# A change to a kernel

A Trainium2 kernel in Tile. Each change is traced through the code before it is run; then its result is given, and at the end why.

## The inputs

From the reference program:

~~~python
D_MODEL = 1024
BATCH = 1
SEQ = 512
DEPTH = 1
D_MIX = 2 * D_MODEL
D_ML = D_MIX // 2
N_ML_HEADS = 4
ML_HEAD_DIM = D_ML // N_ML_HEADS
QK_CONV = 4
ML_CHUNK = 128
D_CV = D_MIX - D_ML
CV_KERNEL = 31
N_IN = 2 * D_ML + D_ML + D_ML + 2 * N_ML_HEADS + 2 * D_CV
D_FF = ((8 * D_MODEL // 3 + 127) // 128) * 128
FFN_KERNEL = 3
N_MOD = 6
EPS = 1e-6
kernel_name = "hymba_style_mlstm_conformer_convffn_block"
_drawn_inputs = setup_inputs
def setup_inputs(seed: int = 0) -> dict:
    key = jax.random.key(seed)
    ks = jax.random.split(key, 24)
    def nrm(k, shape, scale):
        return jax.random.normal(k, shape, jnp.float32) * scale
    def gain(k, shape):
        return 1.0 + nrm(k, shape, 0.05)
    Ly = DEPTH
    fbias = jnp.linspace(3.0, 6.0, N_ML_HEADS, dtype=jnp.float32)[None, :] + nrm(ks[9], (Ly, N_ML_HEADS), 0.1)
    return {
        "x": nrm(ks[0], (BATCH, SEQ, D_MODEL), 1.0),
        "c": nrm(ks[1], (BATCH, D_MODEL), 1.0),
        "ada_w": nrm(ks[2], (Ly, D_MODEL, N_MOD * D_MODEL), 0.5 * D_MODEL ** -0.5),
        "ada_b": nrm(ks[3], (Ly, N_MOD * D_MODEL), 0.02),
        "mix_pre_g": gain(ks[4], (Ly, D_MODEL)),
        "mix_post_g": gain(ks[5], (Ly, D_MODEL)),
        "w_in": nrm(ks[6], (Ly, D_MODEL, N_IN), D_MODEL ** -0.5),
        "qk_conv_w": nrm(ks[7], (Ly, QK_CONV, 2 * D_ML), QK_CONV ** -0.5),
        "qk_conv_b": nrm(ks[8], (Ly, 2 * D_ML), 0.02),
        "igate_b": nrm(ks[10], (Ly, N_ML_HEADS), 0.1),
        "fgate_b": fbias,
        "ml_norm_g": gain(ks[11], (Ly, D_ML)),
        "cv_dw_w": nrm(ks[12], (Ly, CV_KERNEL, D_CV), CV_KERNEL ** -0.5),
        "cv_dw_b": nrm(ks[13], (Ly, D_CV), 0.02),
        "cv_ln_g": gain(ks[14], (Ly, D_CV)),
        "cv_ln_b": nrm(ks[15], (Ly, D_CV), 0.02),
        "w_out": nrm(ks[16], (Ly, D_MIX, D_MODEL), D_MIX ** -0.5),
        "ffn_pre_g": gain(ks[17], (Ly, D_MODEL)),
        "ffn_post_g": gain(ks[18], (Ly, D_MODEL)),
        "ffn_up": nrm(ks[19], (Ly, D_MODEL, 2 * D_FF), D_MODEL ** -0.5),
        "ffn_conv_w": nrm(ks[20], (Ly, FFN_KERNEL, 2 * D_FF), FFN_KERNEL ** -0.5),
        "ffn_conv_b": nrm(ks[21], (Ly, 2 * D_FF), 0.02),
        "ffn_down": nrm(ks[22], (Ly, D_FF, D_MODEL), D_FF ** -0.5),
    }
def setup_inputs(seed=0):
    import zlib
    import numpy as np
    out = dict(_drawn_inputs(seed))
    spreads = {}
    factors = {'mix_pre_g': 3.764,
     'mix_post_g': 3.507,
     'qk_conv_b': 64.0,
     'igate_b': 200.0,
     'ml_norm_g': 5.96,
     'cv_dw_b': 6.54,
     'cv_ln_g': 4.35,
     'cv_ln_b': 22.314,
     'ffn_pre_g': 3.004,
     'ffn_post_g': 3.99,
     'ffn_conv_b': 7.391}
    for name, (base, spread) in spreads.items():
        noise = np.random.default_rng([zlib.crc32(name.encode()), seed]).standard_normal(out[name].shape)
        drawn = base * np.exp(spread * noise) if base else spread * noise
        out[name] = __import__('jax').numpy.asarray(drawn.astype(out[name].dtype))
    for name, factor in factors.items():
        out[name] = (out[name] * factor).astype(out[name].dtype)
    return out
~~~

## The kernel

This version passes the check below. Parts that the changes do not touch are left out, as marked.

~~~python
from contextlib import ExitStack, contextmanager
import numpy as np
import concourse.bass as bass
import concourse.tile as tile
from concourse import mybir
from concourse._compat import with_exitstack
from concourse.masks import make_identity
F32 = mybir.dt.float32
F32R = mybir.dt.float32r
BF16 = mybir.dt.bfloat16
AF = mybir.ActivationFunctionType
ALU = mybir.AluOpType
PSUM = bass.MemoryType.PSUM
P = 128
D = 1024
T = 512
KT = D // P
NT = T // P
H = 4
DH = 256
DFF = 2816
NF = DFF // P
# ... lines 23 to 30 left out
RAWS = 2
VEC = {}
# ... lines 33 to 43 left out
def decoder_layer(ctx, tc, w_glu0, x, xT, c, adaT, vecs, w_glu, w_qko, w_v0, w_v, w_out, w_up, w_down, out):
    nc = tc.nc
    V, S, G, PE = nc.vector, nc.scalar, nc.gpsimd, nc.tensor
    const = ctx.enter_context(tc.tile_pool(name="const", bufs=1))
    slots = ctx.enter_context(tc.tile_pool(name="slots", bufs=SLOTS))
    wpool = ctx.enter_context(tc.tile_pool(name="wpool", bufs=WSLOTS))
    raws = ctx.enter_context(tc.tile_pool(name="raws", bufs=RAWS))
    upool = ctx.enter_context(tc.tile_pool(name="upool", bufs=1))
    dram = ctx.enter_context(tc.tile_pool(name="dram", bufs=1, space=bass.MemoryType.DRAM))
    adas = ctx.enter_context(tc.tile_pool(name="adas", bufs=ADAS))
    vpool = ctx.enter_context(tc.tile_pool(name="vpool", bufs=2))
    cvs = ctx.enter_context(tc.tile_pool(name="cvs", bufs=CVS))
    small = ctx.enter_context(tc.tile_pool(name="small", bufs=6))
    psum = ctx.enter_context(tc.tile_pool(name="psum", bufs=1, space=PSUM))
    @contextmanager
    def in_order():
# ... lines 60 to 64 left out
        for ins in traced[a:]:
            if ins.engine in (V.engine, S.engine, G.engine):
# ... lines 67 to 70 left out
    def slot(name, dt=F32):
        return slots.tile([P, T], dt, tag="t", name=name)
    def mmbank(name):
        return psum.tile([P, T], F32, tag="mm", bufs=4, name=name)
    def atbank(name):
        return psum.tile([P, T], F32, tag="at", bufs=2, name=name)
# ... lines 77 to 79 left out
    def cvbank(name):
        return cvpool[0].tile([P, T], F32, tag="cv", name=name)
    ident = const.tile([P, P], F32, name="ident")
    make_identity(nc, ident)
    ones = const.tile([P, P], F32, name="ones")
    V.memset(ones, 1.0)
    tri = const.tile([P, P], F32, name="tri")
    G.affine_select(out=tri, in_=ones, pattern=[[1, P]], compare_op=ALU.is_ge, fill=0.0, base=0, channel_multiplier=-1)
    cmask = const.tile([P, P], F32, name="cmask")
    V.memset(cmask, 0.0)
    G.affine_select(out=cmask, in_=cmask, pattern=[[1, P]], compare_op=ALU.is_ge, fill=1e30, base=0, channel_multiplier=-1)
    zero = const.tile([P, 1], F32, name="zero")
    V.memset(zero, 0.0)
    mhalf = const.tile([P, NT], F32, name="mhalf")
    V.memset(mhalf, -0.5)
    vec = const.tile([P, NVEC], F32, name="vec")
    cb = const.tile([P, D], F32, name="cb")
# ... lines 97 to 99 left out
    xn = [[slot(f"xn{tt}_{hf}") for hf in range(2)] for tt in range(NT)]
# ... lines 101 to 112 left out
    first_silu = const.tile([P, 1], F32, name="first_silu")
    S.activation(first_silu, zero, AF.Silu)
    mod = const.tile([P, 48], F32, name="mod")
# ... lines 116 to 128 left out
    def w_split(src, name, pool=None, tag="w", eng=None):
# ... lines 130 to 134 left out
        (eng or G).tensor_tensor(out=lo[:, :n], in0=src, in1=hi[:, :n].bitcast(F32), op=ALU.subtract)
        return hi, lo
    def w_load(view, name, pool=None, tag="w"):
        n = view.shape[1]
        r = raws.tile([P, 2048], F32, tag="raw", name=name)
# ... lines 140 to 145 left out
    def mm3(ps, a, b, start, stop):
        PE.matmul(ps, a[0], b[0], start=start, stop=False)
        PE.matmul(ps, a[0], b[1], start=False, stop=False)
        PE.matmul(ps, a[1], b[0], start=False, stop=stop)
    def colsum(acc, n, name):
        ps = atbank(name)
# ... lines 152 to 154 left out
    def bcast(col, n, name, bank=atbank):
        ps = bank(name)
# ... lines 157 to 159 left out
    def rms_bcast(ps, n, scale, name, bank=atbank):
# ... lines 161 to 164 left out
        G.tensor_tensor(out=r[:, :m], in0=t[:, :m], in1=mhalf[:, :m], op=ALU.pow)
# ... lines 166 to 170 left out
    def first_load(k):
        r = raws.tile([P, 2048], F32, tag="raw", name=f"ada{k}")
        for i in range(2):
            nc.sync.dma_start(r[:, i * D : (i + 1) * D], adaT[k][:, i * D : (i + 1) * D])
        first.append(r)
# ... lines 176 to 179 left out
    xjunks = [slot(f"xjunk{hf}") for hf in range(2)]
    TURNED = KT // 2
    def x_turn(tt, xs):
        dg = slot(f"dg{tt}")[:, :P]
# ... lines 184 to 187 left out
    xT_ps = [mmbank(f"xT{j}") for j in range(TURNED)]
    rb_ps = atbank("rb")
    last = None
    for tt in range(NT):
        if tt == 2:
            bp1 = const.tile([P, KT], F32, name="bp1")
            V.tensor_scalar(out=bp1, in0=vcols("ada_b", 0, 2 * KT).rearrange("p (j two) -> p j two", two=2)[:, :, 0], scalar1=1.0, scalar2=None,
                            op0=ALU.add)
            g32 = const.tile([P, KT], F32, name="g32")
# ... lines 197 to 200 left out
        if tt == 1:
            S.activation(cb, cps, AF.Silu)
            cspool.__exit__(None, None, None)
            cvpool.append(ctx.enter_context(tc.tile_pool(name="cvpool", bufs=2, space=PSUM)))
# ... lines 205 to 208 left out
        G.tensor_tensor(out=last[:, 1:], in0=last[:, :1], in1=mhalf[:, :1], op=ALU.pow)
    x_turn(NT - 1, last)
    rb = slot("rb_s")
    part = {}
    def ada_sum(k, i):
        if i == 0:
            part[k] = small.tile([P, 2], F32, tag="adap", name=f"adap{k}")
        junk = small.tile([P, D], BF16, tag="junk", bufs=1, name=f"junk{k}_{i}")
        V.scalar_tensor_tensor(out=junk, in0=first[k][:, i * D : (i + 1) * D], scalar=1.0, in1=cb, op0=ALU.mult, op1=ALU.mult,
                               accum_out=part[k][:, i : i + 1])
    for i in range(2):
        ada_sum(0, i)
    xr = [slot(f"xr{j}") for j in range(KT)]
# ... lines 222 to 226 left out
    def u_tiles(name):
        hi = upool.tile([P, KT, T], F32R, tag="uh", name=f"{name}h")
        lo = upool.tile([P, KT, T], F32R, tag="ul", name=f"{name}l")
        return hi, lo, [(hi[:, j, :], lo[:, j, :]) for j in range(KT)]
    _, _, u = u_tiles("u")
# ... lines 232 to 241 left out
    banks0 = [mmbank(f"glu{i}") if i < 4 else atbank(f"glu{i}") if i < 6 else cvbank(f"glu{i}") for i in range(G0)]
    def passes(wk, k, which):
        for a, b in ((0, 0), (1, 0), (0, 1)):
            for i in which:
                PE.matmul(banks0[i], blk(wk, i)[a], u[k][b], start=k == 0 and a == b, stop=False)
    for k in range(KT):
# ... lines 248 to 262 left out
        V.tensor_scalar(out=gs, in0=part[k][:, :1], scalar1=bp1[:, k : k + 1], scalar2=g32[:, k : k + 1], op0=ALU.add, op1=ALU.mult)
        V.tensor_scalar(out=sh, in0=part[k][:, 1:], scalar1=vcol("ada_b", 2 * k + 1), scalar2=None, op0=ALU.add)
# ... lines 265 to 300 left out
        else:
            for i, ps in enumerate(banks0):
                mm3(ps, blk(wk, i), u[k], False, k == KT - 1)
    opening.__exit__(None, None, None)
    for i, ps in enumerate(banks0):
# ... lines 306 to 310 left out
    def glu_gate(i):
        t = slot(f"gt{i}")
# ... lines 313 to 315 left out
    def proj(ps, pieces, off):
        for k in range(KT):
            mm3(ps, blk(pieces, off + k), u[k], k == 0, k == KT - 1)
    for i in range(G0 // 2):
        glu_gate(i)
    for i in range(G0 // 2, KT):
        glu_weights(i)
        for half in range(2):
            ps = mmbank(f"glu{i}_{half}")
# ... lines 325 to 327 left out
    cvw = const.tile([P, CK * KT], F32, name="cvw")
# ... lines 329 to 331 left out
    gz = const.tile([P, NT, 2 * H], F32, name="gz")
    GB = 2 * H
    def make_v(h):
        n = DH + (0 if h else GB)
        wv = []
        for q in range(0, KT, 4):
            r = raws.tile([P, 2048], F32, tag="raw", name=f"wv{h}_{q}")
# ... lines 339 to 343 left out
            else:
                wv += [tuple(w[:, :n] for w in w_split(r[:, i * n : (i + 1) * n], f"wv{h}_{q + i}")) for i in range(4)]
        dt = F32R if h in SPLIT else F32
        va = vpool.tile([P, 2 * T + 8], dt, tag="vh", name=f"v{h}").rearrange("p (c n) -> p c n", c=NT)
        V.tensor_copy(va[:, :, DH:], ones[:, None, :2].to_broadcast([P, NT, 2]))
        vs[h] = [va[:, cc, :] for cc in range(NT)]
        if h in SPLIT:
            vl = [slot(f"vl{h}_{i}", F32R) for i in range(2)]
            vl = [vl[cc // 2][:, (cc % 2) * DH : (cc % 2 + 1) * DH] for cc in range(NT)]
            vs[h] = [(va[:, cc, :], vl[cc]) for cc in range(NT)]
        banks = [mmbank(f"v{h}_{tt}") for tt in range(NT)]
        for tt, ps in enumerate(banks):
            ts = slice(tt * P, (tt + 1) * P)
            for k in range(KT):
                mm3(ps[:, :n], (u[k][0][:, ts], u[k][1][:, ts]), wv[k], k == 0, k == KT - 1)
            if h == 0:
                V.tensor_tensor(out=gz[:, tt, :], in0=ps[:, DH : DH + GB], in1=vcols("gate_b", 0, GB), op=ALU.add)
            S.activation(va[:, tt, :DH], ps[:, :DH], AF.Copy)
            if h in SPLIT:
                V.tensor_tensor(out=vl[tt], in0=ps[:, :DH], in1=va[:, tt, :DH].bitcast(F32), op=ALU.subtract)
            if tt > 1:
                yield
    def pair(z, hi, lo):
# ... lines 367 to 369 left out
    def conv4(ps, i, name):
        t = slot(f"{name}c")
        w = lambda tap: vcol("qk_conv_w", tap * 16 + i)
        S.activation(t, ps, AF.Identity, bias=vcol("qk_conv_b", i), scale=w(3))
# ... lines 374 to 377 left out
    ghalf = const.tile([P, KT], F32, name="ghalf")
# ... lines 379 to 383 left out
    def head_load(h):
        pieces = []
        for part in range(3):
            pieces += w_load(w_qko[3 * h + part], f"wqko{h}_{part}")
        heads[h] = (pieces, [], [], [])
    def head_proj(h, i):
        pieces, qs, ks, so = heads[h]
        ps = mmbank(f"qko{h}_{i}")
        proj(ps, pieces, i * KT)
        e = 2 * h + i % 2
        if i < 2:
            qs.append(conv4(ps, e, f"q{h}_{i}"))
        elif i < 4:
            ks.append(conv4(ps, 8 + e, f"k{h}_{i}"))
        else:
            t = slot(f"so{h}_{i}")
            S.activation(t, ps, AF.Tanh, scale=0.5)
            so.append(t)
# ... lines 402 to 404 left out
    def attention(h):
        _, qs, ks, so = heads[h]
# ... lines 407 to 409 left out
        for cc in range(NT):
            n = NS[cc]
            sp = atbank(f"s{h}_{cc}")
            for d in range(2):
                if two:
                    mm3(sp[:, :n], [z[:, cc * P : (cc + 1) * P] for z in ks[d]], [z[:, cc * P :] for z in qs[d]], d == 0, d == 1)
# ... lines 416 to 418 left out
            if two:
                E[h][cc] = pair(E[h][cc], *halves_e[cc])
# ... lines 421 to 424 left out
        hn = [slot(f"hn{h}_{i}") for i in range(2)]
        for tt in range(NT):
            o = atbank(f"o{h}_{tt}")
# ... lines 428 to 445 left out
        G.tensor_tensor(out=dm, in0=dm, in1=dm, op=ALU.mult)
        G.tensor_tensor(out=ssq, in0=ssq, in1=dm, op=ALU.add)
        G.tensor_tensor(out=fac, in0=ssq, in1=mhalf, op=ALU.pow)
# ... lines 449 to 452 left out
        for e in range(2):
            tp = atbank(f"hT{h}_{e}")
# ... lines 455 to 459 left out
            hi, lo = slot(f"hh{h}_{e}", F32R), slot(f"hl{h}_{e}", F32R)
# ... lines 461 to 464 left out
    for _ in make_v(0):
        pass
    def g16(name):
        return const.tile([P, NT, H], F32, name=name)
    fpre = gz[:, :, H : 2 * H]
    fa, fe, fu, fl, fr, lf = (g16(f"g_{i}") for i in ("fa", "fe", "fu", "fl", "fr", "lf"))
    S.activation(fa, fpre, AF.Abs)
    S.activation(fe, fa, AF.Exp, scale=-1.0)
    V.tensor_scalar(out=fu, in0=fe, scalar1=1.0, scalar2=None, op0=ALU.add)
    S.activation(fl, fu, AF.Ln)
    V.reciprocal(fr, fu)
    V.scalar_tensor_tensor(out=fa, in0=fu, scalar=-1.0, in1=fe, op0=ALU.add, op1=ALU.subtract)
    V.tensor_tensor(out=fr, in0=fr, in1=fa, op=ALU.mult)
    V.tensor_tensor(out=fl, in0=fl, in1=fr, op=ALU.subtract)
    V.scalar_tensor_tensor(out=lf, in0=fpre, scalar=0.0, in1=fl, op0=ALU.min, op1=ALU.subtract)
# ... lines 480 to 487 left out
    Ms = const.tile([P, T], F32R, name="Ms")
    V.memset(Ms.bitcast(F32), 0.0)
    rowsel = const.tile([P, H], F32R, name="rowsel")
    V.tensor_tensor(out=rowsel, in0=ident[:, :H], in1=ident[:, LOW : LOW + H], op=ALU.add)
    def make_E(h):
        mb = atbank(f"Mb{h}")
        PE.matmul(mb, rowsel[:, h : h + 1].to_broadcast([P, P]), Ms, start=True, stop=True)
        md = slot(f"Md{h}")
# ... lines 496 to 507 left out
    fps = atbank("fcum")
# ... lines 509 to 515 left out
    aps = atbank("aT")
    for tt in range(NT):
        PE.matmul(aps[:H, tt * P : (tt + 1) * P], ga[:, tt, :], ident, start=True, stop=True)
    Mr = slot("Mr")[:H, :]
# ... lines 520 to 523 left out
    mps = atbank("mtok")
# ... lines 525 to 534 left out
    gains = const.tile([P, 4 * KT], F32, name="gains")
    rows_d = [dram.tile([D], F32, tag=f"row{i}", name=f"row_d{i}") for i in range(4)]
    def send_rows(a, n, queue=nc.scalar):
        ps = mmbank(f"gT{a}") if a == KT else atbank(f"gT{a}")
        PE.transpose(ps[:n, :P], gains[:, a : a + n], ident)
        t = slot(f"gTs{a}")[:, :P]
# ... lines 541 to 543 left out
    def row(i, make, name, queue=nc.scalar):
        rows = make(name) if make is not cvtile else [make(f"{name}r{hf}") for hf in range(2)]
        for hf, r in enumerate(rows):
# ... lines 547 to 557 left out
    def token_factor(sq, name):
# ... lines 559 to 561 left out
        G.tensor_tensor(out=r, in0=t, in1=mhalf[:, :1], op=ALU.pow)
# ... lines 563 to 567 left out
    msq = const.tile([P, 2 * NT], F32, name="msq")
    def wo_rows(hf, g):
        return w_load(w_out[hf, g], f"wo{hf}_{g}")
    mixa = [mmbank(f"mixa{tt}") for tt in range(NT)]
    def mix_first(n):
# ... lines 573 to 575 left out
        for tt, ps in enumerate(mixa):
            mm3(ps, (hy[k][0][:, tok(tt)], hy[k][1][:, tok(tt)]), wo[0][n % 4], n == 0, n == 2 * KT - 1)
    ys = [None] * KT
    ysum = const.tile([P, T], F32, name="ysum")
    ysq = const.tile([P, T], F32, name="ysq")
    last_tap = [None]
    def cv_block(j, behind=None):
        tc.cur_priority += LATER
        cp = cvbank(f"cv{j}")
# ... lines 585 to 587 left out
        for d in range(1, SIDE + 1):
# ... lines 589 to 592 left out
            if side is not None:
                G.tensor_tensor(out=side[:, d:], in0=side[:, d:], in1=t[:, d:], op=ALU.add)
# ... lines 595 to 604 left out
        if side is not None:
            G.tensor_tensor(out=y, in0=y, in1=side, op=ALU.add)
        ys[j] = y
        if j:
# ... lines 609 to 613 left out
            if j > 1:
                G.tensor_tensor(out=ysq, in0=ysq, in1=dl, op=ALU.add)
            G.tensor_tensor(out=ysum, in0=mean_of, in1=y, op=ALU.add)
# ... lines 617 to 619 left out
    def norm_mean():
        tot = cvbank("ytot")
# ... lines 622 to 629 left out
    def norm_sums():
        yr.append(colsum(ysq, T, "ry_s"))
    def norm_rows():
        yb = rms_bcast(yr[0], T, 1.0 / D, "ry", cvbank)
        for j in range(KT):
            V.tensor_tensor(out=ys[j], in0=ys[j], in1=yb, op=ALU.mult)
            S.activation(ys[j], ys[j], AF.Silu, bias=vcol("cv_ln_b", j), scale=vcol("cv_ln_g", j))
            hi, lo = slot(f"yh{j}", F32R), slot(f"yl{j}", F32R)
# ... lines 638 to 640 left out
    for h in range(H - 1):
# ... lines 642 to 656 left out
        if h + 1 in SPLIT:
            for zs in heads[h + 1][1:3]:
                zs[:] = [pair(z, slot(f"qkh{h}", F32R), slot(f"qkl{h}", F32R)) for z in zs]
# ... lines 660 to 665 left out
        for _ in steps:
# ... lines 667 to 693 left out
    for _ in steps:
        pass
    spare.append(upool.tile([P, KT, T], F32, tag="ul", name="spare"))
# ... lines 697 to 703 left out
    mg = [slot(f"mg{tt}") for tt in range(NT)]
    x1 = [[slot(f"x1_{tt}_{hf}") for hf in range(2)] for tt in range(NT)]
# ... lines 706 to 710 left out
    for tt, ps in enumerate(mixa):
        V.tensor_tensor(out=mg[tt], in0=ps, in1=g1r[0], op=ALU.mult)
        sq_sum(ps, msq[:, 2 * tt : 2 * tt + 1], f"mixa{tt}")
    banks = [atbank(f"mixb{tt}") if tt < 2 else cvbank(f"mixb{tt}") for tt in range(NT)]
    for n_, k in enumerate(MIX[:KA]):
        if n_ % 4 == 0:
            wo = wo_rows(1, n_ // 4)
        for tt, ps in enumerate(banks):
            mm3(ps, (hy[k][0][:, tok(tt)], hy[k][1][:, tok(tt)]), wo[n_ % 4], n_ == 0, False)
# ... lines 720 to 723 left out
    HT = T // 2
    u2h = upool.tile([P, 2, KT, HT], F32R, tag="uh", name="u2h")
    u2l = upool.tile([P, 2, KT, HT], F32R, tag="ul", name="u2l")
    uns = {}
    def chain_sums(tt):
        ps = banks[tt]
# ... lines 730 to 734 left out
    def chain_x(tt, r):
        xsq = small.tile([P, 2], F32, tag="xsq", name=f"xsq{tt}")
        for hf, m in enumerate((mg[tt], uns[tt][1])):
            V.scalar_tensor_tensor(out=x1[tt][hf], in0=m, scalar=r, in1=x1[tt][hf], op0=ALU.mult, op1=ALU.add)
            sq_sum(x1[tt][hf], xsq[:, hf : hf + 1], f"x1_{tt}_{hf}")
        for hf, un in enumerate(uns[tt]):
            V.tensor_tensor(out=un, in0=x1[tt][hf], in1=gs2r[hf], op=ALU.mult)
        return token_factor(xsq, f"rf{tt}")
    def chain_u(tt, r):
        for hf, un in enumerate(uns[tt]):
            V.scalar_tensor_tensor(out=un, in0=un, scalar=r, in1=sh2r[hf], op0=ALU.mult, op1=ALU.add)
    turned = {}
    def turn_tile(tt):
        turned[tt] = [atbank(f"xT{tt}_{hf}") for hf in range(2)]
# ... lines 749 to 751 left out
    def turn_out(tt):
        for hf, tp in enumerate(turned[tt]):
            js = slice(NT * hf, NT * (hf + 1))
            part = tp.rearrange("p (j t) -> p j t", j=NT)
            hi, lo = (z[:, tt // 2, js, (tt % 2) * P : (tt % 2 + 1) * P] for z in (u2h, u2l))
            S.activation(hi, part, AF.Copy)
            last_lo[0] = V.tensor_tensor(out=lo, in0=part, in1=hi.bitcast(F32), op=ALU.subtract)
    def mix_last(tt, a, b):
        for n_, k in enumerate(MIX[KA:]):
            if a <= n_ < b:
                mm3(banks[tt], (hy[k][0][:, tok(tt)], hy[k][1][:, tok(tt)]), wo[n_], False, n_ == 2 * KT - KA - 1)
    def raw_up(i):
        r = raws.tile([P, 2048], F32, tag="raw", name=f"wup{i}")
# ... lines 765 to 767 left out
    def up_split(i, r, pool, tag):
        q = len(up_w[i])
        up_w[i].append(w_split(r[:, q * T : (q + 1) * T], f"wup{i}_{q * T}", pool, tag, V))
    NE = 3
    early = []
    def up_half(th, i, only=None):
        for half, ps in enumerate(early[i]):
            if only not in (None, half):
                continue
            for k in range(KT):
                mm3(ps[:, th * HT : (th + 1) * HT], blk(up_w[i], half * KT + k), (u2h[:, th, k, :], u2l[:, th, k, :]), k == 0, k == KT - 1)
    up_w = {0: w_load(w_up[0], "wup0", slots, "t")}
    raw1 = raw_up(1)
    send_rows(KT, 2 * KT, nc.sync)
    gs2r = row(1, cvtile, "gs2", nc.sync)
    sh2r = row(2, cvtile, "sh2", nc.sync)
    raw2 = raw_up(2)
    early += [[mmbank(f"up{i}_{half}") for half in range(2)] for i in range(2)]
    with in_order():
        for tt in range(3):
            mix_last(tt, 0, 2 * KT - KA)
        up_split(1, raw1, slots, "t")
        r = chain_sums(0)
        up_split(1, raw1, slots, "t")
        r = chain_x(0, r)
        chain_u(0, r)
        turn_tile(0)
        mix_last(3, 0, 7)
        r = chain_sums(1)
        up_split(1, raw1, slots, "t")
        r = chain_x(1, r)
        chain_u(1, r)
        turn_out(0)
        turn_tile(1)
        mix_last(3, 7, 2 * KT - KA)
        r = chain_sums(2)
        turn_out(1)
        r = chain_x(2, r)
        up_split(1, raw1, slots, "t")
        chain_u(2, r)
        up_half(0, 0)
        turn_tile(2)
        r = chain_sums(3)
        up_split(2, raw2, wpool, "w")
        r = chain_x(3, r)
        up_split(2, raw2, wpool, "w")
        chain_u(3, r)
        up_half(0, 1)
        up_split(2, raw2, wpool, "w")
        early.append([cvbank(f"up2_{half}") for half in range(2)])
        up_half(0, 2, 0)
        turn_tile(3)
        turn_out(2)
        up_split(2, raw2, wpool, "w")
        turn_out(3)
    up_half(0, 2, 1)
    for i in range(NE):
        up_half(1, i)
    for tt in range(NT):
        for hf in range(2):
            nc.scalar.dma_start(x1_d[tt][hf], x1[tt][hf])
    def halves(z):
        return z.rearrange("p (h t) -> p h t", h=2)
    def conv3(ps, i, name):
        t = cvtile(f"{name}c")
        w = lambda tap: vcol("ffn_conv_w", tap * 44 + i)
        S.activation(t, ps, AF.Identity, bias=vcol("ffn_conv_b", i), scale=w(2))
        for d in range(1, 3):
            V.scalar_tensor_tensor(out=t[:, d:], in0=ps[:, : T - d], scalar=w(2 - d), in1=t[:, d:], op0=ALU.mult, op1=ALU.add)
        return t
    NM = NF // 2
    g2_d = [dram.tile([P, 3 * HT], F32, tag=f"g2d{m}", name=f"g2d{m}") for m in range(NM)]
    t2_d = [dram.tile([P, T], F32, tag=f"t2d{m}", name=f"t2d{m}") for m in range(NM)]
    pairs = []
    turn, held = [], [False]
    def behind_turn(op):
        if held[0]:
            tc.add_manual_dep(op.ins, turn[-1].ins.name, mybir.DependencyInfo(mybir.DependencyClass.NoSync, mybir.DependencyReason.DATA),
                              reason="order on VectorE")
    def split(src, hi, lo):
        S.activation(hi, src, AF.Copy)
        behind_turn(V.tensor_tensor(out=lo, in0=src, in1=hi.bitcast(F32), op=ALU.subtract))
    def form_sums(m, F):
        a11, a21, a12, a22 = (F[:, b * HT : (b + 1) * HT] for b in range(4))
        s1, s2 = ysum[:, :HT], ysum[:, HT:]
        s4 = ysq[:, (m % 2) * HT : (m % 2 + 1) * HT]
        V.tensor_tensor(out=s1, in0=a21, in1=a22, op=ALU.add)
# ... lines 855 to 868 stand in the diff
    own_d = [dram.tile([P, 4 * T], F32, tag=f"own{m}", name=f"own{m}") for m in range(SPILLED)]
    B11, B21, B12, B22 = ([(u2h[:, th, kh * NT + k, :], u2l[:, th, kh * NT + k, :]) for k in range(NT)] for th, kh in ((0, 0), (0, 1), (1, 0), (1, 1)))
    tforms = {n: [] for n in ("t1", "t2", "t3", "t4")}
    def flat(z):
        return z.rearrange("p k t -> p (k t)")
    def token_forms(j):
        full = {}
        for n, th, kh in (("b12", 1, 0), ("b11", 0, 0), ("b22", 1, 1), ("b21", 0, 1)):
            ks = slice(kh * NT + 2 * j, kh * NT + 2 * j + 2)
            full[n] = slot(f"{n}_{j}")
            G.tensor_tensor(out=full[n], in0=flat(u2h[:, th, ks, :]).bitcast(F32), in1=flat(u2l[:, th, ks, :]).bitcast(F32), op=ALU.add)
        b11, b12, b21, b22 = (full[n] for n in ("b11", "b12", "b21", "b22"))
        V.tensor_tensor(out=b22, in0=b22, in1=b12, op=ALU.subtract)
        V.tensor_tensor(out=b12, in0=b12, in1=b11, op=ALU.subtract)
        V.tensor_tensor(out=b11, in0=b22, in1=b11, op=ALU.add)
        V.tensor_tensor(out=b21, in0=b21, in1=b11, op=ALU.subtract)
        for n, z in (("t1", b12), ("t3", b22), ("t2", b11), ("t4", b21)):
            hi, lo = slot(f"{n}h{j}", F32R), slot(f"{n}l{j}", F32R)
            split(z, hi, lo)
            tforms[n] += [tuple(y[:, h * HT : (h + 1) * HT] for y in (hi, lo)) for h in range(2)]
    up_raw = []
    def up_load(i, order):
        if not up_raw:
            up_raw.extend(raws.tile([P, 2048], F32, tag="raw", name=f"wups{n}") for n in range(2))
        for q in order:
            nc.sync.dma_start(quarter(up_raw[i % 2], q), quarter(w_up[i], q))
    def quarter(r, b):
        return r[:, b * T : (b + 1) * T]
    def added_split(src, name):
        hi, lo = (wpool.tile([P, T], F32R, tag="w", name=f"{name}{n}") for n in "hl")
        S.activation(hi, src, AF.Copy)
        S.activation(lo, src, AF.Copy, scale=-1.0)
        G.dma_start(lo, src, accum_op=ALU.add)
        return hi, lo
    def form_product(ps, w, b, start, stop):
        for k in range(NT):
            a = tuple(z[:, k * P : (k + 1) * P] for z in w)
            for n, (x, y) in enumerate(((a[0], b[k][0]), (a[0], b[k][1]), (a[1], b[k][0]))):
                PE.matmul(ps, x, y, start=start and k == 0 and n == 0, stop=stop and k == NT - 1 and n == 2, skip_group_check=True)
    sforms = {}
    def first_products(i):
        X, Z, W = mmbank(f"upx{i}"), mmbank(f"upz{i}"), atbank(f"upw{i}")
        w = sforms[i]
        form_product(X[:, :HT], w["p1"], B11, True, False)
        form_product(Z[:, :HT], w["p7"], tforms["t3"], True, False)
        form_product(X[:, HT:], w["p5"], tforms["t1"], False, True)
        form_product(W[:, :HT], w["p6"], tforms["t2"], True, True)
        return X, Z, W
    def between(i, X, Z, W):
        p15, u2 = slot(f"p15_{i}"), slot(f"u2_{i}")[:, :HT]
        S.activation(p15[:, HT:], X[:, HT:], AF.Copy)
        S.activation(p15[:, :HT], W[:, :HT], AF.Copy)
        V.tensor_tensor(out=u2, in0=X[:, :HT], in1=p15[:, :HT], op=ALU.add)
        V.tensor_tensor(out=Z[:, :HT], in0=Z[:, :HT], in1=u2, op=ALU.add)
        V.tensor_tensor(out=X[:, HT:], in0=X[:, HT:], in1=u2, op=ALU.add)
        V.tensor_tensor(out=Z[:, HT:], in0=Z[:, :HT], in1=p15[:, HT:], op=ALU.add)
    def last_products_up(X, Z, w):
        form_product(X[:, :HT], w["p2"], B21, False, True)
        form_product(X[:, HT:], w["p3"], B22, False, True)
        form_product(Z[:, :HT], w["p4"], tforms["t4"], False, True)
    def plain_half(ps, pieces, off):
        for k in range(KT):
            mm3(halves(ps), blk(pieces, off + k), (u2h[:, :, k, :], u2l[:, :, k, :]), k == 0, k == KT - 1)
        return ps
    def plain_unit(i):
        if i < NE:
            return early[i]
        if i < 4:
            pieces = w_load(w_up[i], f"wup{i}")
        else:
            r = raws.tile([P, 2048], F32, tag="raw", name=f"wup{i}")
            nc.sync.dma_start(r, w_up[i])
            pieces = [added_split(quarter(r, q), f"wup{i}_{q}") for q in range(4)]
        bank = cvbank if i == SUNITS[0] - 1 else mmbank
        return [plain_half(bank(f"up{i}_{half}"), pieces, half * KT) for half in range(2)]
    def unit_out(i, a, g, F):
        S.activation(g, g, AF.Silu)
        V.tensor_tensor(out=F[:, (i % 2) * T : (i % 2 + 1) * T], in0=a, in1=g, op=ALU.mult)
    def ada_fetch(i):
        r = adas.tile([P, D], F32, tag="ada", name=f"ada_{i}")
        nc.scalar.dma_start(r, adaT[i // 2][:, (i % 2) * D : (i % 2 + 1) * D])
        return r
    def ada_add(i, r):
        junk = small.tile([P, D], BF16, tag="junk", bufs=1, name=f"junk_{i}")
        V.scalar_tensor_tensor(out=junk, in0=r, scalar=1.0, in1=cb, op0=ALU.mult, op1=ALU.mult, accum_out=mod[:, i : i + 1])
    def own_out(m):
        for n, pair in enumerate(pairs[m]):
            for e, z in enumerate(pair):
                nc.scalar.dma_start(own_d[m][:, (2 * n + e) * T : (2 * n + e + 1) * T], z.bitcast(F32))
    g2 = []
    MS = SUNITS[0] // 2
    Fs = {}
    def open_F(m):
        Fs[m] = vpool.tile([P, 2 * T + 8], F32, tag="vh", name=f"F{m}")
# ... lines 963 to 969 stand in the diff
            hi, lo = wpool.tile([P, T], F32R, tag="w", name=f"{name}h"), wpool.tile([P, T], F32R, tag="w", name=f"{name}l")
            split(r[b], hi, lo)
            out[name[:2]] = (hi, lo)
        return out
    def load1(m, q=None):
        if q is None:
            r = wd_raw(m, 1)
            nc.sync.dma_start(r[:, T:], w_down[m][:, T:])
            q = [quarter(r, b) for b in range(4)]
        else:
            for b in range(1, 4):
                nc.sync.dma_start(q[b], quarter(w_down[m], b))
        loaded[m] = q
    def forms1(m):
        t3, b11, b12, b22 = loaded[m]
# ... lines 985 to 995 stand in the diff
            pa, pg = plain_unit(i)
            if m < MS - 1:
                unit_out(i, conv3(pa, i, f"fa{i}"), conv3(pg, NF + i, f"fg{i}"), Fs[m])
            elif i % 2 == 0:
                even = pa, pg
            if i in (3, 4):
                token_forms(i - 3)
        if m < MS - 1:
            form_sums(m, Fs[m])
            form_parts(m, Fs[m])
            own_out(m)
    up_load(2 * MS, (0, 2, 3, 1))
    up_load(2 * MS + 1, range(4))
    def places(i):
        return [quarter(up_raw[i % 2], q) for q in range(4)]
    def weight_form(i, name, z, how=w_split):
        sforms.setdefault(i, {})[name] = how(z, f"wup{i}_{name}")
    def value_part(i, n):
        return added_split(places(i)[n], f"wup{i}_{n}")
    with in_order():
        i = 2 * MS
        fetched = [ada_fetch(40 + n) for n in range(2)]
        a11, a12, a21, a22 = places(i)
        weight_form(i, "p1", a11)
        V.tensor_tensor(out=a11, in0=a11, in1=a21, op=ALU.subtract)
        V.tensor_tensor(out=a21, in0=a21, in1=a22, op=ALU.add)
        weight_form(i, "p7", a11)
        weight_form(i, "p5", a21)
        ea = conv3(even[0], i - 2, f"fa{i - 2}")
        V.tensor_tensor(out=a11, in0=a22, in1=a11, op=ALU.subtract)
        weight_form(i, "p6", a11)
        eg = conv3(even[1], NF + i - 2, f"fg{i - 2}")
        value = [value_part(i + 1, n) for n in range(2)]
        unit_out(i - 2, ea, eg, Fs[MS - 1])
        before = i - 1, conv3(pa, i - 1, f"fa{i - 1}"), pg
        for m in range(MS, NM):
            i, j = 2 * m, 2 * m + 1
            more_to_come = m + 1 < NM
            open_F(m)
            banks = first_products(i)
            if not more_to_come:
                for n in (1, 2):
                    load1(n, [slot(f"wd1_{n}_{b}") for b in range(4)])
            pa = plain_half(cvbank(f"up{j}_0"), value, 0)
            s4 = slot(f"s4_{m}")
            V.tensor_tensor(out=s4, in0=a12, in1=a11, op=ALU.subtract)
            weight_form(i, "p2", a12, added_split)
# ... lines 1043 to 1064 stand in the diff
                load1(0, [slot("wd1_0t"), early_raw[:, :T], early_raw[:, T:], slot("wd1_0b")])
            if m == NM - 1:
                wide = adas.tile([P, D], F32, tag="ada", name="g2r")
                g2.append(row(3, lambda n: [wide[:, :T], wide[:, T:]], "g2"))
            ada = [(40 + 2 * (m - MS) + n, fetched[n]) for n in range(2)] if m < MS + 4 else []
            if more_to_come:
                weight_form(i + 2, "p1", a11)
# ... lines 1072 to 1097 stand in the diff
                fetched = [ada_fetch(42 + 2 * (m - MS) + n) for n in range(2)]
            if m == MS + 4:
# ... lines 1100 to 1126 stand in the diff
        nc.sync.dma_start(r[:, :T], w_down[m][:, :T])
        nc.sync.dma_start(r[:, T : 2 * T], w_down[m][:, 3 * T :])
        nc.sync.dma_start(r[:, 2 * T : 3 * T], t2_d[m])
    def forms2(m):
# ... lines 1131 to 1167 stand in the diff
            for which in ("p1", "p5", "p7", "p6"):
                prod1(m, which)
    for which in ("p1", "p5", "p6", "p7"):
        for m in range(M1, NM):
            prod1(m, which)
        if which == "p1":
            sp1 = [slot(f"sp1_{q}") for q in range(2)]
            for q in range(2):
                S.activation(sp1[q], p1[q], AF.Copy)
        elif which == "p5":
            sp5 = [slot(f"sp5_{q}") for q in range(2)]
            for q in range(2):
                S.activation(sp5[q], p5[q], AF.Copy)
        elif which == "p6":
            su = [slot(f"su_{q}") for q in range(2)]
            for q in range(2):
                V.tensor_tensor(out=su[q], in0=p6[q], in1=sp1[q], op=ALU.add)
            for q in range(2):
                V.tensor_tensor(out=p5[q], in0=p5[q], in1=su[q], op=ALU.add)
        else:
            for q in range(2):
                V.tensor_tensor(out=p7[q], in0=p7[q], in1=su[q], op=ALU.add)
            for q in range(2):
                turn.append(V.tensor_tensor(out=sp5[q], in0=p7[q], in1=sp5[q], op=ALU.add))
    def prod2(m, which, q):
        a12, a22, s4 = g2[m]
        ps, form, w = {"p2": (p1, a12, "b2"), "p3": (p5, s4, "b4"), "p4": (p7, a22, "t4")}[which]
        a, b = part(form, q), w2[m][w]
        for i, (x, y) in enumerate(((a[0], b[0]), (a[0], b[1]), (a[1], b[0]))):
            PE.matmul(ps[q], x, y, start=False, stop=m == NM - 1 and i == 2, skip_group_check=True)
    for q in range(2):
        sq_sum(sp5[q], fsq[:, 2 * (2 + q) + 1 : 2 * (2 + q) + 2], f"c22_{q}")
    for q in range(2):
        V.tensor_tensor(out=sp5[q], in0=sp5[q], in1=g2r[1], op=ALU.mult)
    xrs = []
    for m in range(NM):
        if m >= G2A:
            held[0] = m > G2A
            g2[m] = forms_g2(m)
        held[0] = m >= G2A
        w2[m] = forms2(m)
        if M2 - NT <= m < M2:
            tt = m - M2 + NT
            xrs.append([cvtile(f"xr{tt}_{hf}") if tt < 2 else slot(f"xr{tt}_{hf}") for hf in range(2)])
            for hf in range(2):
                nc.sync.dma_start(xrs[tt][hf], x1_d[tt][hf])
        if m + 3 < NM:
            load2(m + 3)
        if m + 5 < NM:
            load_g2(m + 5)
        if 0 < m < M2:
            for which in ("p2", "p3", "p4"):
                for n in (0, 1) if m == 1 else (m,):
                    for q in range(2):
                        prod2(n, which, q)
    def last_products(tt):
        for which in ("p2", "p3") if tt < 2 else ("p4",):
            for m in range(M2, NM):
                prod2(m, which, tt % 2)
    def last(tt, hf):
        if tt >= 2:
            return p7[tt % 2] if hf == 0 else sp5[tt % 2]
        return (p5 if hf else p1)[tt]
    def last_square(tt, hf):
        sq_sum(last(tt, hf), fsq[:, 2 * tt + hf : 2 * tt + hf + 1], f"dn{tt}_{hf}")
    scaled = {(2 + q, 1): sp5[q] for q in range(2)}
    def last_scale(tt, hf):
        scaled[tt, hf] = m = slot(f"fo{tt}_{hf}")
        V.tensor_tensor(out=m, in0=last(tt, hf), in1=g2r[hf], op=ALU.mult)
    def last_factor(tt):
        return token_factor(fsq[:, 2 * tt : 2 * tt + 2], f"ro{tt}")
    def last_out(tt, r, hf):
        m = scaled[tt, hf]
        V.scalar_tensor_tensor(out=m, in0=m, scalar=r, in1=xrs[tt][hf], op0=ALU.mult, op1=ALU.add)
        (nc.scalar if hf else nc.sync).dma_start(out[tok(tt), hf * T : (hf + 1) * T], m)
    with in_order():
# ... lines 1244 to 1271 left out
def _layout(i):
# ... lines 1273 to 1292 left out
    parts = [vecs[n] if n in vecs else vec(f(n)[0]) for n in VEC]
# ... lines 1294 to 1296 left out
    return {
# ... lines 1298 to 1302 left out
        "vecs": c_(np.concatenate(parts, 1)),
# ... lines 1304 to 1308 left out
        "w_up": tiles(f("ffn_up")[0], [b * DFF + j * P for j in range(NF) for b in range(2)], 2),
        "w_down": c_(f("ffn_down")[0].reshape(NF // 2, 2, P, 2, T).transpose(0, 2, 1, 3, 4).reshape(NF // 2, P, 4, T)[:, :, [2, 0, 1, 3]]
                     .reshape(NF // 2, P, 2 * D)),
    }
def kernel(**inputs):
# ... lines 1314 to 1317 left out
    for name, a in _layout(inputs).items():
        arrays[f"in_{name}"] = a
        args.append(nc.dram_tensor(f"in_{name}", a.shape, mybir.dt.from_np(a.dtype), kind="ExternalInput").ap())
# ... lines 1321 to 1327 left out
~~~

## The check

Each version is built for the chip and then run in the instruction-level simulator with its race detector on. The run must end, and the outputs must be finite and agree with the reference within bounds. A version can fail by a data race, a semaphore race, a deadlock, NaN or inf, wrong values, a read of memory that it has not written, or a refusal by the build. The simulator fills memory that was never written with NaN and refuses most reads of bytes that still belong to an earlier tile. Tile gives a tile its slot at its first write; tiles of one tag take their slots in the order in which the code first writes them, while other ready work may be reordered; a deadlock over slots is found when the kernel is built.

## Change 1, to the kernel above

~~~diff
--- before.py
+++ after.py
@@ -855,14 +855,18 @@
         V.tensor_tensor(out=a21, in0=a11, in1=a21, op=ALU.subtract)
         V.tensor_tensor(out=s2, in0=s1, in1=a11, op=ALU.subtract)
         V.tensor_tensor(out=s4, in0=a12, in1=s2, op=ALU.subtract)
-    def form_parts(m, F):
+    def form_highs(m, F):
         pairs.append([(slot(f"fh{m}_{n}", F32R), slot(f"fl{m}_{n}", F32R)) for n in range(2)])
         for (hi, _), z in zip(pairs[m], (F[:, :T], ysum)):
             S.activation(hi, z, AF.Copy)
         nc.scalar.dma_start(g2_d[m][:, :T], F[:, T : 2 * T])
         nc.scalar.dma_start(g2_d[m][:, T:], ysq[:, (m % 2) * HT : (m % 2 + 1) * HT])
+    def form_lows(m, F):
         for (hi, lo), z in zip(pairs[m], (F[:, :T], ysum)):
             V.tensor_tensor(out=lo, in0=z, in1=hi.bitcast(F32), op=ALU.subtract)
+    def form_parts(m, F):
+        form_highs(m, F)
+        form_lows(m, F)
     SUNITS = tuple(range(8, NF, 2))
     SPILLED = 4
     ORDER = [*range(SPILLED, NM), *range(SPILLED)]
@@ -963,7 +967,7 @@
     w_down = [w_down[m] for m in ORDER]
     loaded = {}
     def wd_raw(m, n):
-        return raws.tile([P, 2048], F32, tag="raw", name=f"wd{n}_{m}") if m % 4 < 2 else more[:, m % 2, :]
+        return raws.tile([P, 2048], F32, tag="raw", name=f"wd{n}_{m}") if (m - 3) % 4 < 2 else more[:, m % 2, :]
     def parts(r, names):
         out = {}
         for name, b in names:
@@ -985,11 +989,42 @@
         V.tensor_tensor(out=t3, in0=b22, in1=b12, op=ALU.subtract)
         V.tensor_tensor(out=b12, in0=b12, in1=b11, op=ALU.subtract)
         V.tensor_tensor(out=b22, in0=b22, in1=b12, op=ALU.subtract)
-    def parts1(m):
-        r = loaded.pop(m)
-        w1[m] = parts(r, [(f"b1_{m}", 1), (f"t1_{m}", 2), (f"t3_{m}", 0), (f"t2_{m}", 3)])
-        nc.sync.dma_start(t2_d[m], r[3])
+    def part_b(m):
+        w1[m] = {"b1": added_split(loaded[m][1], f"b1_{m}")}
+    def parts1(m, a=0, b=3):
+        r = loaded.pop(m) if b == 3 else loaded[m]
+        names = [] if m in w1 else [(f"b1_{m}", 1)]
+        names += [(f"t1_{m}", 2), (f"t3_{m}", 0), (f"t2_{m}", 3)][a:b]
+        w1[m] = w1.get(m, {}) | parts(r, names)
+        if b == 3:
+            nc.sync.dma_start(t2_d[m], r[3])
     w1 = {}
+    again = {}
+    def reload(m):
+        again[m] = [(slot(f"fh{m}_{n}b", F32R), slot(f"fl{m}_{n}b", F32R)) for n in range(2)]
+        for n, pair in enumerate(again[m]):
+            for e, z in enumerate(pair):
+                G.dma_start(z.bitcast(F32), own_d[m][:, (2 * n + e) * T : (2 * n + e + 1) * T])
+    M1 = NM - 2
+    M2 = NM - 3
+    fsq = const.tile([P, 2 * NT], F32, name="fsq")
+    def load_g2(m):
+        nc.sync.dma_start(kept[:, m % 5, :], g2_d[ORDER[m]])
+    def part(form, q):
+        return tuple(z[:, q * P : (q + 1) * P] for z in form)
+    def halves_of(pair):
+        return [tuple(z[:, h * HT : (h + 1) * HT] for z in pair) for h in range(2)]
+    def prod1(m, which):
+        (a11, s3), (s1, s2) = (halves_of(z) for z in pairs[m])
+        ps, form, w = {"p1": (p1, a11, "b1"), "p5": (p5, s1, "t1"), "p7": (p7, s3, "t3"), "p6": (p6, s2, "t2")}[which]
+        for q in range(2):
+            mm3(ps[q], part(form, q), w1[m][w], m == 0, m == NM - 1)
+    def opening_products(m):
+        for which in ("p1", "p5", "p7", "p6"):
+            if m == 1 and which == "p7":
+                prod1(0, "p6")
+            if m or which != "p6":
+                prod1(m, which)
     for m in range(MS):
         open_F(m)
         for i in (2 * m, 2 * m + 1):
@@ -1043,22 +1078,22 @@
             weight_form(i, "p4", a22)
             bj, ba, bg = before
             bg = conv3(bg, NF + bj, f"fg{bj}")
-            weight_form(i, "p3", s4, added_split)
+            weight_form(i, "p3", s4)
             if more_to_come:
                 for n, q in ((i, 2), (i, 0), (j, 0), (i, 3), (j, 1), (i, 1)):
                     up_load(n + 2, (q,))
             unit_out(bj, ba, bg, Fs[m - 1])
             gate = [value_part(j, 2)]
             form_sums(m - 1, Fs[m - 1])
+            between(i, *banks)
             if not more_to_come:
                 forms1(0)
-            between(i, *banks)
             gate.append(value_part(j, 3))
             if more_to_come:
                 up_load(j + 2, (2, 3))
-            form_parts(m - 1, Fs[m - 1])
-            if m - 1 < SPILLED:
-                own_out(m - 1)
+            form_highs(m - 1, Fs[m - 1])
+            if more_to_come:
+                form_lows(m - 1, Fs[m - 1])
             if m == NM - 2:
                 send_rows(3 * KT, KT)
                 early_raw = adas.tile([P, D], F32, tag="ada", name="wd1_0")
@@ -1072,26 +1107,33 @@
                 V.tensor_tensor(out=a11, in0=a11, in1=a21, op=ALU.subtract)
                 V.tensor_tensor(out=a21, in0=a21, in1=a22, op=ALU.add)
             else:
+                part_b(0)
+            va = conv3(pa, j, f"fa{j}")
+            if not more_to_come:
                 parts1(0)
                 forms1(1)
-            va = conv3(pa, j, f"fa{j}")
+                part_b(1)
+                for n in (3, 4):
+                    load1(n)
             if more_to_come:
                 weight_form(i + 2, "p7", a11)
                 weight_form(i + 2, "p5", a21)
                 value = [value_part(j + 2, 0)]
                 V.tensor_tensor(out=a11, in0=a22, in1=a11, op=ALU.subtract)
+            if m - 1 < SPILLED:
+                own_out(m - 1)
             X, Z, _ = banks
             last_products_up(X, Z, sforms[i])
             pg = plain_half(cvbank(f"up{j}_1"), gate, 0)
             vx, vz = conv3(X, i, f"fa{i}"), conv3(Z, NF + i, f"fg{i}")
+            if not more_to_come:
+                parts1(1, 0, 2)
             if more_to_come:
                 weight_form(i + 2, "p6", a11)
                 value.append(value_part(j + 2, 1))
             for n, r in ada[:1]:
                 ada_add(n, r)
             unit_out(i, vx, vz, Fs[m])
-            if not more_to_come:
-                parts1(1)
             for n, r in ada[1:]:
                 ada_add(n, r)
             if m < MS + 3:
@@ -1100,27 +1142,39 @@
                 ada_done(40, 48)
                 gain(3, 40, "ffn_post_g")
             before = j, va, pg
+        p1 = [atbank(f"p1_{q}") for q in range(2)]
+        p5 = [mmbank(f"p5_{q}") for q in range(2)]
+        p6 = [cvbank(f"p6_{q}") for q in range(2)]
+        p7 = [mmbank(f"p7_{q}") for q in range(2)]
+        more = upool.tile([P, 2, 2048], F32, tag="uh", name="wdmore")
+        kept = upool.tile([P, 5, 3 * HT], F32, tag="ul", name="g2kept")
+        load1(5)
         bj, ba, bg = before
-        unit_out(bj, ba, conv3(bg, NF + bj, f"fg{bj}"), Fs[NM - 1])
-        form_sums(NM - 1, Fs[NM - 1])
-        form_parts(NM - 1, Fs[NM - 1])
+        bg = conv3(bg, NF + bj, f"fg{bj}")
+        opening_products(0)
+        part_b(2)
+        parts1(1, 2)
+        opening_products(1)
+        forms1(2)
+        unit_out(bj, ba, bg, Fs[NM - 1])
+        parts1(2)
+        opening_products(2)
+        for m in range(3, 6):
+            forms1(m)
+            part_b(m)
+            parts1(m)
+            load1(m + 3)
+            if m == 3:
+                form_lows(NM - 2, Fs[NM - 2])
+            elif m == 4:
+                form_sums(NM - 1, Fs[NM - 1])
+                form_parts(NM - 1, Fs[NM - 1])
+            if m > 4:
+                reload(m - 5)
+                load_g2(m - 5)
+            for which in ("p1", "p5", "p7", "p6"):
+                prod1(m, which)
     g2r = g2[0]
-    def reload(m):
-        pairs.append([(slot(f"fh{m}_{n}b", F32R), slot(f"fl{m}_{n}b", F32R)) for n in range(2)])
-        for n, pair in enumerate(pairs[-1]):
-            for e, z in enumerate(pair):
-                G.dma_start(z.bitcast(F32), own_d[m][:, (2 * n + e) * T : (2 * n + e + 1) * T])
-    pairs = pairs[SPILLED:]
-    g2_d = [g2_d[m] for m in ORDER]
-    M1 = NM - 2
-    M2 = NM - 3
-    fsq = const.tile([P, 2 * NT], F32, name="fsq")
-    p1 = [atbank(f"p1_{q}") for q in range(2)]
-    p5 = [mmbank(f"p5_{q}") for q in range(2)]
-    p6 = [cvbank(f"p6_{q}") for q in range(2)]
-    p7 = [mmbank(f"p7_{q}") for q in range(2)]
-    more = upool.tile([P, 2, 2048], F32, tag="uh", name="wdmore")
-    kept = upool.tile([P, 5, 3 * HT], F32, tag="ul", name="g2kept")
     def load2(m):
         r = wd_raw(m + NM, 2)
         loaded[m] = [quarter(r, b) for b in range(3)]
@@ -1131,37 +1185,25 @@
         r = loaded.pop(m)
         behind_turn(V.tensor_tensor(out=r[2], in0=r[0], in1=r[2], op=ALU.subtract))
         return parts(r, [(f"b2_{m}", 0), (f"b4_{m}", 1), (f"t4_{m}", 2)])
-    def load_g2(m):
-        nc.sync.dma_start(kept[:, m % 5, :], g2_d[m])
     def forms_g2(m):
         r = kept[:, m % 5, :]
         h, l, s = slot(f"g2h{m}", F32R), slot(f"g2l{m}", F32R), slot(f"s4{m}", F32R)
         split(r[:, :T], h, l)
         split(r[:, T:], s[:, :HT], s[:, HT:])
         return [(h[:, :HT], l[:, :HT]), (h[:, HT:], l[:, HT:]), (s[:, :HT], s[:, HT:])]
-    def part(form, q):
-        return tuple(z[:, q * P : (q + 1) * P] for z in form)
-    def halves_of(pair):
-        return [tuple(z[:, h * HT : (h + 1) * HT] for z in pair) for h in range(2)]
-    def prod1(m, which):
-        (a11, s3), (s1, s2) = (halves_of(z) for z in pairs[m])
-        ps, form, w = {"p1": (p1, a11, "b1"), "p5": (p5, s1, "t1"), "p7": (p7, s3, "t3"), "p6": (p6, s2, "t2")}[which]
-        for q in range(2):
-            mm3(ps[q], part(form, q), w1[m][w], m == 0, m == NM - 1)
     G2A = 3
     w2, g2 = {}, {}
-    for m in range(SPILLED):
-        reload(m)
-    for m in range(NM):
-        if m > 1:
-            forms1(m)
-            parts1(m)
+    for m in range(6, NM):
+        forms1(m)
+        parts1(m)
+        if m - 5 < SPILLED:
+            reload(m - 5)
         if m + 3 < NM:
             load1(m + 3)
         else:
             load2(m + 3 - NM)
-        if m < 5:
-            load_g2(m)
+        if m < NM - 1:
+            load_g2(m - 5)
         if m >= NM - G2A:
             g2[m - NM + G2A] = forms_g2(m - NM + G2A)
         if m < M1:
~~~

### Trace

1. Hunks, in order.
 - `form_parts` is split into `form_highs` (appends to `pairs`, hi casts, two `g2_d` stores) and `form_lows` (VectorE subtracts). Tag "t" slots.
 - `wd_raw` picks "raw" by `(m - 3) % 4 < 2`, else `more[:, m % 2, :]`.
 - `part_b`, staged `parts1(m, a, b)`, a dict `again` filled by `reload`, and the moved `M1`, `M2`, `fsq`, `load_g2` (now `g2_d[ORDER[m]]`), `part`, `halves_of`, `prod1`; new `opening_products`.
 - Streaming loop: p3 uses `w_split`, `between` precedes `forms1(0)`, `own_out` moves down, and the last trip prepares w1[0] and part of w1[1].
 - Tail: p1/p5/p6/p7 banks, `more`, `kept` and products 0..5 move inside `in_order`. `pairs = pairs[SPILLED:]`, `g2_d = [...]` and the up-front reloads go.
 - Down loop starts at 6; `reload(m - 5)`, `load_g2(m - 5)`.

2. Numbers. NF = 2816/128 = 22, NM = 11, SUNITS = (8, 10, ...), MS = 4, SPILLED = 4, and ORDER = 4,5,6,7,8,9,10,0,1,2,3.

3. Does `wd_raw` still alternate safely? load1: 3,4 raw; 5 more[1], 6 more[0]; 7,8 raw; 9 more[1], 10 more[0]. load2 passes 11..21: 11,12 raw, 13 more[1], 14 more[0], and so on. Within a parity of `more` the indices are four apart, and each is popped by `parts1` or `forms2` before the next load is written in code. `load1(5)` precedes any use and comes after `more = upool.tile(...)`. This closes.

4. Does the staged `parts1` produce all four forms? m=0: `part_b(0)` makes b1, then `names` is empty plus three, and loaded[0] is popped. m=1: `part_b(1)`; `parts1(1, 0, 2)` makes t1 and t3 and keeps loaded; `parts1(1, 2)` has a=2, b=3, makes t2, pops, and stores t2_d[1] from r[3]. m=2: `part_b(2)` precedes `forms1(2)`. The visible lines of `forms1` write t3, b12 and b22; its first line is out of view as printed, but b11 is an input to `b12 - b11`. The older code took b1 from the same quarter after forms1, and every printed write leaves b11 alone. This closes on the printed lines.

5. Does the PSUM accumulation start once per bank? p1, p5, p7 and p6 have one bank per q, with `start` at m == 0. `opening_products(0)` skips p6; `opening_products(1)` runs p1, p5, then `prod1(0, "p6")` before p7 and its own p6. So start=True is first in each bank. The delayed p6 lets cv banks drain: `bg = conv3(bg, ...)` is written before any p6 product. p1 takes "at", p5 and p7 take the four "mm". X and Z are read by `vx, vz`, and W by `between`, all earlier in code. No bank trouble.

6. Is `part` safe to rebind earlier? `part = {}` serves `ada_sum` in the opening; the new `def part` executes just before the plain loop, after the printed uses `part[k]`. `turn_out` has its own local. This closes.

7. Which activations does `prod1` read? `(a11, s3), (s1, s2) = (halves_of(z) for z in pairs[m])`, with w1[m]. Weights: `w_down = [w_down[m] for m in ORDER]`, so load1(0) brings original pair-of-units 4, load1(6) brings 10, load1(7) brings 0. Activations: `form_highs` appends in original order, so pairs[0] is original 0. The removed `pairs = pairs[SPILLED:]` shifted index 0 to original 4, and the removed append in `reload` placed originals 0..3 at 7..10. Does any new line replace that? `load_g2` gained `ORDER[m]`; `prod1` did not. `again[m]` is written by `reload`, and no printed line reads it. So prod1(0) multiplies units 0-1's activations with units 8-9's down weights; prod1(7) multiplies original 7 by weights for 0. The second-phase g2 values are matched with their weights, but p1, p5, p6 and p7 are mismatched in every term. If the version runs, values are finite and grossly wrong.

8. What does the same index do to slots? Tile releases a tile only after all its accessors, and `pairs[0..3]` now have accessors in `prod1(0..3)`. Before, their last accessor was `own_out`, which freed 16 slots (four tiles each, 2 KiB per partition). Now they stay held from their creation until the tail.

9. Live "t" slots under the changed lifetimes. Trip m=9 has `form_highs(8)` and `form_lows(8)`: pairs 0..8 is 36 tiles. The token forms t1..t4 hold 16 (2 trips of `token_forms`, 4 names, hi and lo), since `first_products(20)` and the last `t4` use are still ahead. That is 52. Trip m=10: after first_products(20), t1, t2, t3 free 12, leaving t4's 4; `load1(1)` and `load1(2)` take 8 slots; s4, p15 and u2 come and go; `form_highs(9)` adds 2 hi tiles, and load1(0) adds 2. Without temporaries that is 36+4+8+2+2 = 52 again, with s4_10, p15_10 and u2_10 raising it to as much as 55 until p3 and `between` finish. Nothing of pairs[0..8] can be given up before: their readers are the products, whose banks and weights (`part_b(0)`, `parts1(0)`) come later in the `in_order` streams.

10. Can SLOTS be that large? SLOTS is in lines left out. SBUF gives about 208 KiB per partition usable, as the SBUF page of the Trainium skill states. Known pools: upool uh and ul 32 KiB; raws 16; vpool 2 x 4.03 = 8; cb 4; ysum, ysq, Ms 6; ident, ones, tri, cmask 2; vec, cvw and the rest several; adas at least 8 (`early_raw` and `wide` coexist); cvs near 8 for the gs2 and sh2 halves. That is about 87, which by the page's figure would leave about 121 KiB, or 60 tiles of 2 KiB for slots and wpool together. wpool must hold p-forms and value pieces: p1, p5, p6, p7 plus two value splits is 12 tiles, and more with p2, p3, p4. That puts SLOTS near or below 48, while 52 or more are needed. The exact total cannot be formed, but the margin points to exhaustion.

11. What happens on exhaustion? The slot wanted by fl8, wd1_2 or fh9 waits for the release of pairs[0], which waits for prod1(0). prod1(0) needs w1[0], whose hi and lo splits stand behind the blocked ScalarE and VectorE instructions under `in_order`. That is a cycle over slots, found while the kernel is built.

12. Do other parts race? `reload` tiles are written by GpSimd DMAs and read by nobody, so they only cost slots. `kept[:, m % 5, :]`: load_g2(0..4) at m=5..9, each in its own place. No further fault.

13. Weighing. The missing ORDER in `prod1` is certain. It either pins 16 extra slots into a cycle at build time, or, if SLOTS is unusually large, gives mismatched products and wrong values. The build comes first, and the space estimate favours the cycle. The forecast is a deadlock over slots, with wrong values as the alternative.

Verdict before the run: it deadlocks (chance of passing: 3 in 100).

### Result

The version deadlocked.

~~~text
DeadlockException: Deadlock detected!
Tile s4_8_6218 (needed by I-6219, InstTensorTensor from kernel.py::1076) is waiting for a slot of tag 't' of pool 'slots' (bufs=44); all of that tag's slots are held by fh0_0_4579, fh0_1_4581, fh1_0_4714, fh1_1_4716, fh2_0_4925, fh2_1_4927, fh3_0_5269, fh3_1_5271, fh4_0_5523, fh4_1_5525, fh5_0_5773, fh5_1_5775, fh6_0_6023, fh6_1_6025, fl0_0_4580, fl0_1_4582, fl1_0_4715, fl1_1_4717, fl2_0_4926, fl2_1_4928, fl3_0_5270, fl3_1_5272, fl4_0_5524, fl4_1_5526, fl5_0_5774, fl5_1_5776, fl6_0_6024, fl6_1_6026, t1h0_4694, t1h1_4823, t1l0_4695, t1l1_4824, t2h0_4702, t2h1_4831, t2l0_4703, t2l1_4832, t3h0_46 [cut]
If the tiles on a line above must be live at the same time, raise bufs= for their tag or give some of them another tag.
  line 1364, in kernel: with tile.TileContext(nc, schedule_with_timeline_sim=True) as tc:
~~~

## Trying a fix

Steps 7 and 8 found it: `prod1` reads `pairs[m]` without `ORDER`. The message lists pairs 0 to 6, 28 tiles; with 16 token forms that fills `bufs=44`, so `s4_8` waits. `prod1` must take `ORDER[m]`, from `again` for the reloaded four.

~~~diff
--- before.py
+++ after.py
@@ -1016,5 +1016,5 @@
         return [tuple(z[:, h * HT : (h + 1) * HT] for z in pair) for h in range(2)]
     def prod1(m, which):
-        (a11, s3), (s1, s2) = (halves_of(z) for z in pairs[m])
+        (a11, s3), (s1, s2) = (halves_of(z) for z in (again if m >= NM - SPILLED else pairs)[ORDER[m]])
         ps, form, w = {"p1": (p1, a11, "b1"), "p5": (p5, s1, "t1"), "p7": (p7, s3, "t3"), "p6": (p6, s2, "t2")}[which]
         for q in range(2):
~~~

Products 0 to 6 read pairs 4 to 10, and 7 to 10 read `again[0]` to `again[3]`, each filled before use. Pairs 0 to 3 then end at `own_out`, so `s4_8` meets about 28 held tiles, and the last trip peaks near 40 of 44. `form_lows(9)` precedes both `form_sums(10)` and `prod1(5)`. The residual risk is a wait in `wpool`, whose size is not printed, or a fault in the staged tail; both look small. Chance of passing: 86 in 100.

The patched version passed the check.

The pass confirms that mapping the index in `prod1` ends the slot cycle at `s4_8` and gives values within bounds; the patched version was not run on a chip. It cures the fault and keeps the staged tail and the separate `again` tiles, with no part of the change given up. The slot peak near 40 and the wait feared in `wpool`, whose size is not printed, were not measured.

## Why change 1 failed

Tile frees a tile only after all its accessors, so a wrong index into a list of tiles can lengthen lifetimes as well as spoil values. The release of pairs[0] here needed `w1[0]`, which is made in trip 10 and written in part on VectorE, behind the blocked instruction under `in_order`, whose body is partly left out. The first token forms to be released, those of `t3`, are last read by `first_products(20)`, also in trip 10. Before the change, `pairs = pairs[SPILLED:]` and the appends in the old `reload` protected the read in `prod1`.

On a chip. The build stops while the instructions are being ordered, so no program exists and nothing reaches a chip.

The trace in hindsight. The forecast was right. Steps 7 and 8 decided it.

One phrase of step 11 is false: "The slot wanted by fl8, wd1_2 or fh9". It was `s4_8`, in trip 8. Its wait was not for pairs[0] alone, since the token forms that also held slots come free earlier in the code.

Step 9 therefore follows trips never reached. There, "`load1(1)` and `load1(2)` take 8 slots" is also false at that point: each writes `q[1]` to `q[3]`, 6 in all, and `forms1` first writes `q[0]`. It places `load1(0)` in trip 10; that call belongs to `m == NM - 2`, trip 9. Its `p15_10` and `u2_10` would be `p15_20` and `u2_20`, since `between` names them by `i`.

Step 4 says of `forms1` that "its first line is out of view as printed"; that is false, as the kernel prints `t3, b11, b12, b22 = loaded[m]`. Its conclusion stands.

Step 10 guessed SLOTS from left-out lines, "near or below 48"; the message settles 44.

Step 7's wrong values were never seen in a run; the patched version lacks that fault.

To carry over. When a change drops a reslicing or reindexing of a list of tiles, check every remaining index into it, then recount the slots of the tag at each trip with the lifetimes the new readers impose.
